# A change to a kernel

A Trainium2 kernel in raw Bass for eight cores. Each change is traced through the code before it is run; then its result is given, and at the end why.

## The inputs

From the reference program:

~~~python
D_MODEL = 1024
BATCH = 1
SEQ = 1024
DEPTH = 1
DEC_BATCH = 1
DEC_SEQ = 512
PAST_LEN = 128
GRID_W = 64
HEAD_DIM = 64
ATTN_HEADS = 8
ATTN_KV_HEADS = 2
ATTN_GROUP = ATTN_HEADS // ATTN_KV_HEADS
ATTN_WIDTH = ATTN_HEADS * HEAD_DIM
KV_WIDTH = ATTN_KV_HEADS * HEAD_DIM
Q_BLOCK = 128
ROPE_THETA = 10000.0
RWKV_HEADS = 8
RWKV_HEAD = 64
RWKV_WIDTH = RWKV_HEADS * RWKV_HEAD
DECAY_LORA = 64
AAA_LORA = 64
GATE_LORA = 128
N_DIR = 2
LNX_EPS = 64e-5
N_BRANCH = 2
D_FF = ((-(-8 * D_MODEL // 3) + 255) // 256) * 256
NORM_EPS = 1e-6
OFF_Q = 0
OFF_K = OFF_Q + ATTN_WIDTH
OFF_V = OFF_K + KV_WIDTH
OFF_R = OFF_V + KV_WIDTH
OFF_RK = OFF_R + RWKV_WIDTH
OFF_RV = OFF_RK + RWKV_WIDTH
OFF_WD = OFF_RV + RWKV_WIDTH
OFF_AD = OFF_WD + N_DIR * DECAY_LORA
OFF_GD = OFF_AD + N_DIR * AAA_LORA
OFF_GATE = OFF_GD + GATE_LORA
IN_COLS = OFF_GATE + N_BRANCH * D_MODEL
SHIFT_COLS = OFF_GATE - OFF_R
kernel_name = "hybrid_axial_gqa_rwkv7_bidir_encoder"
_drawn_inputs = setup_inputs
def setup_inputs(seed: int = 0) -> dict:
    key = jax.random.key(seed)
    ks = jax.random.split(key, 32)
    nrm = lambda k, shape, s: jax.random.normal(k, shape, jnp.float32) * s
    gain = lambda k, shape: 1.0 + 0.05 * jax.random.normal(k, shape, jnp.float32)
    L = DEPTH
    return {
        "x_prompt": nrm(ks[0], (BATCH, SEQ, D_MODEL), 1.0),
        "x_sample": nrm(ks[1], (DEC_BATCH, DEC_SEQ, D_MODEL), 1.0),
        "ln_mix_pre": gain(ks[2], (L, D_MODEL)),
        "ln_mix_post": gain(ks[3], (L, D_MODEL)),
        "ln_ffn_pre": gain(ks[4], (L, D_MODEL)),
        "ln_ffn_post": gain(ks[5], (L, D_MODEL)),
        "w_in": nrm(ks[6], (L, D_MODEL, IN_COLS), D_MODEL ** -0.5),
        "q_gain": gain(ks[7], (L, HEAD_DIM)),
        "k_gain": gain(ks[8], (L, HEAD_DIM)),
        "shift_mu": jax.random.uniform(ks[9], (L, SHIFT_COLS), jnp.float32),
        "w0": jax.random.uniform(ks[10], (L, N_DIR, RWKV_WIDTH), jnp.float32, -6.0, 0.0),
        "w_up": nrm(ks[11], (L, N_DIR, DECAY_LORA, RWKV_WIDTH), 0.5 * DECAY_LORA ** -0.5),
        "a0": nrm(ks[12], (L, N_DIR, RWKV_WIDTH), 0.2),
        "a_up": nrm(ks[13], (L, N_DIR, AAA_LORA, RWKV_WIDTH), 0.2 * AAA_LORA ** -0.5),
        "g_up": nrm(ks[14], (L, GATE_LORA, RWKV_WIDTH), GATE_LORA ** -0.5),
        "k_k": 0.85 + nrm(ks[15], (L, RWKV_WIDTH), 0.05),
        "k_a": gain(ks[16], (L, RWKV_WIDTH)),
        "r_k": nrm(ks[17], (L, RWKV_HEADS, RWKV_HEAD), 0.1),
        "lnx_w": gain(ks[18], (L, RWKV_WIDTH)),
        "lnx_b": nrm(ks[19], (L, RWKV_WIDTH), 0.01),
        "w_branch": nrm(ks[20], (L, N_BRANCH, ATTN_WIDTH, D_MODEL), ATTN_WIDTH ** -0.5),
        "w_out": nrm(ks[21], (L, D_MODEL, D_MODEL), D_MODEL ** -0.5),
        "w_ffn_in": nrm(ks[22], (L, D_MODEL, 2 * D_FF), D_MODEL ** -0.5),
        "w_ffn_out": nrm(ks[23], (L, D_FF, D_MODEL), D_FF ** -0.5),
    }
def setup_inputs(seed=0):
    import zlib
    import numpy as np
    out = dict(_drawn_inputs(seed))
    spreads = {}
    factors = {'q_gain': 8.0, 'k_gain': 8.0, 'w_up': 2.75, 'lnx_b': 26.205, 'k_k': 3.248, 'lnx_w': 3.169}
    for name, (base, spread) in spreads.items():
        noise = np.random.default_rng([zlib.crc32(name.encode()), seed]).standard_normal(out[name].shape)
        drawn = base * np.exp(spread * noise) if base else spread * noise
        out[name] = __import__('jax').numpy.asarray(drawn.astype(out[name].dtype))
    for name, factor in factors.items():
        out[name] = (out[name] * factor).astype(out[name].dtype)
    return out
~~~

## The kernel

This version passes the check below. Parts that the changes do not touch are left out, as marked.

~~~python
from contextlib import ExitStack
import numpy as np
import concourse.bass as bass
from concourse import mybir
F32 = mybir.dt.float32
F32R = mybir.dt.float32r
ALU = mybir.AluOpType
ACT = mybir.ActivationFunctionType
AX = mybir.AxisListType
P = 128
CORES = 8
D = 1024
KD = D // P
N_PROMPT, N_SAMPLE = 1024, 512
TB = 256
NB = N_PROMPT // TB
NPRE = NB - 1
PRE = NPRE * TB
N = PRE + TB
HALO = TB + 2
CB = TB // P
SLOTS_PRE = PRE // P
NCH = N // P
HD = 64
# ... lines 25 to 27 left out
WIDTH = HEADS * HD
KW = WIDTH // P
PAIRS = KW
D_FF = 2816
KF = D_FF // P
# ... lines 33 to 45 left out
class Arena:
    def __init__(self, nc, ctx, tag):
        self.nc, self.ctx, self.tag = nc, ctx, tag
    def sb(self, name, shape, dt=F32):
        return self.ctx.enter_context(self.nc.sbuf_tensor(f"{self.tag}_{name}", list(shape), dt))
    def ps(self, name, shape=(P, 512), dt=F32):
        return self.ctx.enter_context(self.nc.psum_tensor(f"{self.tag}_{name}", list(shape), dt))
def product(pe, out, w, x, kt, start=True, stop=True):
# ... lines 54 to 60 left out
        self.sem, self.at, self.ends, n = sem, {}, [], 0
# ... lines 62 to 95 left out
        self.ln = [a.sb(name, [P, KD]) for name in self.NORMS]
# ... lines 97 to 109 left out
def preparation(a, sem, kind, const, scaled, at, uT, wd_s, ad_s, gd_s, lora_ready, stored, bonus_s=None, gt_s=None, lent=None):
# ... lines 111 to 113 left out
    W = 2 * TB if OWN else PRE
    par_s, rkh_s, ka1_s, sel_s, hs_s, id_s, ones_s = (
# ... lines 116 to 122 left out
    if OWN:
        sq_s, er_s = lent["sq"], a.sb("er", [P, W])
    else:
        sq_s = kd_s
# ... lines 127 to 179 left out
        done = lambda ins, name: act_prep.done(ins, u, name)
# ... lines 181 to 191 left out
                act.wait_ge(dve_prep.sem, dve_prep.value(u - 1, "before"))
# ... lines 193 to 253 left out
        done = lambda ins, name: dve_prep.done(ins, u, name)
# ... lines 255 to 312 left out
            done(dve.tensor_tensor(sig_s[:, 0:w], cum_s[:, 0:w], sig_s[:, 0:w], ALU.subtract), "before")
# ... lines 314 to 342 left out
    def pe_piece(pe, u, piece):
        done = lambda ins, name: pe_prep.done(ins, u, name)
# ... lines 345 to 383 left out
        if piece == 10 and OWN:
            pe.wait_ge(dve_prep.sem, dve_prep.value(u, "rb"))
            act_did("g")
            done(pe.matmul(PR[:, 2 * TB:3 * TB], hs_s[:, :], sq_s[:, 0:TB], start=True, stop=True), "sumrb")
    def finished(eng):
# ... lines 389 to 395 stand in the diff
        sem = lambda name: ctx.enter_context(nc.semaphore("pr_" + name))
        QK, QUARTERS = 2, KD // 2
        BANKS = 6
        h_hi, h_lo = (a.sb(n, [P, KD, NB, HALO], F32R) for n in ("h_hi", "h_lo"))
        rms = a.sb("rms", [P, NB, HALO])
        ln_s = const.ln[0]
        mu_s, mu1, muh = (a.sb(n, [P, NB_IN]) for n in ("mu", "mu1", "muh"))
        eps_s = a.sb("eps", [P, 1])
        w_s = [a.sb(f"w{i}", [P, KD * P]) for i in range(2)]
        w_hi = [a.sb(f"whi{i}", [P, KD, P], F32R) for i in range(2)]
        w_lo = [a.sb(f"wlo{i}", [P, KD, P], F32R) for i in range(2)]
# ... lines 407 to 409 left out
        RING = 3
        sq_s = z_s[:, :, :, :].rearrange("p i g n -> p (i g n)")[:, 0:RING * QK * HALO].rearrange(
            "p (r k n) -> p r k n", r=RING, k=QK)
        u_ps = [a.ps(f"u_ps{i}") for i in range(BANKS)]
        ones_in, const_in, par_ready = sem("ones_in"), sem("const_in"), sem("par_ready")
        par_in, x_in = sem("par_in"), [sem(f"x_in{i}") for i in range(QUARTERS)]
        squares, sums, stds, rstds = sem("squares"), sem("sums"), sem("stds"), sem("rstds")
        h_hi_ready, h_lo_ready, mu_ready = sem("h_hi_ready"), sem("h_lo_ready"), sem("mu_ready")
        w_loaded = [sem(f"w_loaded{i}") for i in range(2)]
        w_hi_ready, w_lo_ready = sem("w_hi_ready"), sem("w_lo_ready")
# ... lines 420 to 425 stand in the diff
        products_to = lambda b: at_product[b, NB - 1] + 1
        split_view = lambda tile: tile[:, :].rearrange("p (k n) -> p k n", k=KD)
        z_of = lambda b: {B_WD: wd_s, B_AD: ad_s, B_K: k_att}.get(b)
        STORED = [b for b in range(NB_IN) if z_of(b) is None]
        def z_tile(b):
            tile = z_s[:, b % 2, :, :] if z_of(b) is None else z_of(b).rearrange("p (g n) -> p g n", g=NB)
            return tile[:, first(b):NB, :]
        def wait_stored(eng, b):
            eng.wait_ge(z_stored[b % 2], 16 * sum(i % 2 == b % 2 for i in STORED if i <= b))
        def wait_lora(pe):
            pe.wait_ge(const_in, const.LOADED)
            pe.wait_ge(tanh_done, 1)
            pe.wait_ge(mixed, B_AD + 1)
        pre = preparation(Arena(nc, ctx, "pp"), lambda name: ctx.enter_context(nc.semaphore("pp_" + name)), "pre",
                          const, scaled, at, uT, wd_s, ad_s, None, wait_lora, wait_stored)
        x_s = pre.work[:, 0:KD * HALO].rearrange("p (i k n) -> p i k n", i=QUARTERS, k=QK)
# ... lines 442 to 455 left out
        with nc.Block() as block:
            @block.sync
            def _(sp):
                def load(b):
                    if b >= 2:
                        sp.wait_ge(w_lo_ready, b - 1)
                    sp.dma_start(w_s[b % 2][:, :], at["w_in"][b]).then_inc(w_loaded[b % 2], 16)
                def begin(b, g):
# ... lines 464 to 469 stand in the diff
                        if b in B_Q:
                            place = uT[B_Q[0]][:, B_Q.index(b) * TB:(B_Q.index(b) + 1) * TB]
                        sp.dma_start(place, z_tile(b)).then_inc(z_stored[b % 2], 16)
                sp.dma_start(const.ones[:, :], at["ones"]).then_inc(ones_in, 16)
                for tile, src in ((ln_s, at["ln_mix_pre"]), (mu_s, at["mu"])):
                    sp.dma_start(tile[:, :], src).then_inc(par_in, 16)
                for g in range(NB):
                    for i in range(QUARTERS):
                        if g:
                            sp.wait_ge(h_lo_ready, KD * (g - 1) + QK * (i + 1))
                            sp.wait_ge(squares, QUARTERS * (g - 1) + i + 1)
                        sp.dma_start(x_s[:, i, :, :], at["xT"][g][:, i * QK:(i + 1) * QK, :]).then_inc(x_in[i], 16)
                    if g == 0:
                        load(0)
                        const.load(sp, at, const_in)
                        pre.sync_start(sp)
                load(1)
# ... lines 487 to 492 stand in the diff
                    if g == NB - 1:
                        u = u_s[b % 2][:, first(b):NB, :]
                        pool.wait_ge(u_scaled, products_to(b))
                        if b:
                            pool.wait_ge(mixed, b)
                        pool.tensor_tensor(t_s[:, first(b):NB, :], u[:, :, 0:TB], u[:, :, 2:HALO], ALU.add).then_inc(neighbours, 1)
                for g in range(NB):
                    for i in range(QUARTERS):
                        n = g * QUARTERS + i
                        pool.wait_ge(x_in[i], 16 * (g + 1))
                        if n >= RING:
                            pool.wait_ge(sums, n - RING + 1)
                        pool.tensor_tensor(sq_s[:, n % RING, :, :], x_s[:, i, :, :], x_s[:, i, :, :], ALU.mult).then_inc(squares, 1)
                walk(nothing, end, lambda u, i: pre.pool(pool, u, i))
            @block.scalar
            def _(act):
                def split(b):
# ... lines 510 to 512 left out
                    act.activation(w_hi[b % 2][:, :, :], split_view(w_s[b % 2]), ACT.Copy).then_inc(w_hi_ready, 1)
# ... lines 514 to 516 left out
                def end(b, g):
# ... lines 518 to 524 left out
                    if b == B_WD:
                        act.wait_ge(mixed, b + 1)
                        act.activation(wd_s, wd_s, ACT.Tanh).then_inc(tanh_done, 1)
                act.wait_ge(mu_ready, 1)
                for g in range(NB):
                    for i in range(QUARTERS):
                        act.wait_ge(x_in[i], 16 * (g + 1))
                        for k in range(i * QK, (i + 1) * QK):
                            act.activation(h_hi[:, k, g, :], x_s[:, i, k % QK, :], ACT.Copy, scale=ln_s[:, k:k + 1])\
                                .then_inc(h_hi_ready, 1)
                        if g == 0 and i == QUARTERS - 1:
                            split(0)
                    act.wait_ge(sums, QUARTERS * (g + 1))
                    act.activation(rms[:, g, :], pre.PR[:, g % 2 * 512:g % 2 * 512 + HALO], ACT.Sqrt, scale=1.0 / D,
                                   bias=eps_s[:, :]).then_inc(stds, 1)
                walk(begin, end, lambda u, i: pre.act(act, u, i))
            @block.vector
            def _(dve):
                def split(b):
                    dve.wait_ge(w_hi_ready, b + 1)
                    if b >= 2:
                        dve.wait_ge(product_done, products_to(b - 2))
                    dve.tensor_tensor(w_lo[b % 2][:, :, :], split_view(w_s[b % 2]), w_hi[b % 2][:, :, :].bitcast(F32),
                                      ALU.subtract).then_inc(w_lo_ready, 1)
# ... lines 549 to 588 left out
            def _(pe):
                def sum_squares(g):
                    for n in range(g * QUARTERS, (g + 1) * QUARTERS):
                        pe.wait_ge(squares, n + 1)
                        if g >= 2:
                            pe.wait_ge(stds, g - 1)
                        for k in range(QK):
                            mm = pe.matmul(pre.PR[:, g % 2 * 512:g % 2 * 512 + HALO], const.ones[:, :], sq_s[:, n % RING, k, :],
                                           start=n % QUARTERS == 0 and k == 0, stop=n % QUARTERS == QUARTERS - 1 and k == QK - 1)
                        mm.then_inc(sums, 1)
# ... lines 599 to 612 left out
def attend_and_prepare(nc, const, first_tiles, banks, begin, scaled, br_s, gt_s, wd_s, ad_s, k_att, uT, at):
    ctx = ExitStack()
    with ctx:
        a = Arena(nc, ctx, "at")
        sem = lambda name: ctx.enter_context(nc.semaphore("at_" + name))
# ... lines 618 to 632 left out
        after = 3 * TB + P
# ... lines 634 to 638 left out
        bank = lambda tile, i: tile[:, i * TG:(i + 1) * TG]
# ... lines 640 to 644 left out
        own = preparation(Arena(nc, ctx, "po"), lambda name: ctx.enter_context(nc.semaphore("po_" + name)), "own",
# ... lines 646 to 649 left out
        eps_set, squares, sums, roots, spread, norms, turned, normed = (
# ... lines 651 to 689 left out
        with nc.Block() as block:
# ... lines 691 to 717 left out
            def _(act):
                act.wait_ge(eps_set, 1)
                def attend(what, u, *i):
# ... lines 721 to 739 left out
                    if what == "shift":
                        kt = i[0]
# ... lines 742 to 817 left out
            def _(pe):
                def attend(what, u, *i):
# ... lines 820 to 873 left out
                    if what == "shift":
                        kt = i[0]
# ... lines 876 to 900 left out
NBLK = P // BLOCK
SOLVED = 2 * 4 * NBLK
AHEAD = 4
# ... lines 904 to 926 left out
def recurrence(nc, ctx, const, y_s, S_own, ring, scaled, first, banks, blocks_a, blocks_z, fetch_end, at):
    sem = lambda name: ctx.enter_context(nc.semaphore("rw_" + name))
# ... lines 929 to 946 left out
    SL, SZ = AHEAD + 3, 4
# ... lines 948 to 966 left out
    tables_in, masks_in, zeroed, entered, fetched = (
        sem(m) for m in ("tables_in", "masks_in", "zeroed", "entered", "fetched"))
# ... lines 969 to 983 left out
    both = [f"{i}{d}" for i in R2 for d in D2]
# ... lines 985 to 1007 left out
        for _, r, n in Begin.LATER:
# ... lines 1009 to 1032 left out
    def place(m, d, rr, h):
        at = ((2 * d + rr) * 2 + h) * NBLK
# ... lines 1035 to 1110 left out
        done = lambda ins, name: dve_solve.done(ins, m, name)
# ... lines 1112 to 1135 left out
    def front_products(pe, r, n):
        done = lambda ins, name: pe_front.done(ins, r, name)
        def bank_free(m):
            if r >= AHEAD and r % 2 == 0:
                pe.wait_ge(act_turn.sem, act_turn.value(r - AHEAD + 1, ("X", "bk")[m]))
# ... lines 1141 to 1168 left out
    def run():
        with ExitStack() as stage:
# ... lines 1171 to 1175 left out
            Z, X = ([a.sb(f"{m}{s}", [P, 2, 2 * P]) for s in range(SZ)] for m in "ZX")
            T = [[a.sb(f"T{i}{d}", [P, 2 * P]) for d in D2] for i in R2]
# ... lines 1178 to 1182 left out
            with nc.Block() as block:
                @block.sync
                def _(sp):
                    for d in D2:
                        sp.dma_start(level_s[:, d, :, :], at["levels"][d].rearrange("l p n -> p l n")).then_inc(tables_in, 16)
                    def scan(r, n):
                        if r == FETCH_AT and n == 0:
# ... lines 1190 to 1196 stand in the diff
                        if what == "X":
                            pool.wait_ge(z_in, 4 * 16 * (r // 2 + 1))
                            if r >= SZ:
                                pool.wait_ge(pe_scan.sem, pe_scan.value(r - SZ, "u_1"))
                            pool_turn.done(pool.tensor_tensor(
                                Z[r % SZ][:, :, :].rearrange("p d (h b i) -> p (d h) b i", h=2, i=BLOCK),
                                Zc_s[r % 2][:, :, :].unsqueeze(2).broadcast_to([P, 4, NBLK, BLOCK]),
                                same_s[:, :].rearrange("p (b i) -> p b i", i=BLOCK).unsqueeze(1)
# ... lines 1205 to 1207 left out
                def _(act):
                    def turn(r, what):
# ... lines 1210 to 1215 left out
                        if what == "X":
                            if r >= SZ:
                                act.wait_ge(dve_level.sem, dve_level.whole((r - SZ) // 2 + 1))
                            act.wait_ge(pe_turn.sem, pe_turn.value(r, "X"))
# ... lines 1220 to 1228 left out
                    def scan(r, n):
                        for d in D2:
# ... lines 1231 to 1236 left out
                            if n == 4 and goes_on(r):
                                p, s = pair_of(r, d), step_of(r)
                                act.wait_ge(pe_scan.sem, pe_scan.value(r, f"ys_{d}"))
                                for h in range(2):
                                    q = half(h)
                                    scale = scaled.between[q, p, d:d + 1] if own(r) else scaled.keep[q, p, s:s + 1]
# ... lines 1243 to 1303 left out
                def _(pe):
# ... lines 1305 to 1322 left out
                    def level(m, n, part):
                        done = lambda ins, name: pe_level.done(ins, m, name)
                        for i in R2:
                            r = 2 * m + i
                            for d in D2:
# ... lines 1328 to 1334 left out
                                        pe.wait_ge(act_turn.sem, act_turn.value(r, "X"))
# ... lines 1336 to 1350 left out
                                if part == "end":
                                    pe.wait_ge(dve_level.sem, dve_level.value(m, f"T{n}_{i}{d}"))
# ... lines 1353 to 1409 left out
FETCHED = 4
def spare_parts(spare):
    x, sq = (spare[:, i * KD * TB:(i + 1) * KD * TB].rearrange("p (k n) -> p k n", k=KD) for i in range(2))
    at = 2 * KD * TB
# ... lines 1414 to 1422 stand in the diff
    ctx = ExitStack()
    with ctx:
        a = Arena(nc, ctx, "fi")
        sem = lambda name: ctx.enter_context(nc.semaphore("fi_" + name))
        RING = FETCHED
        FFN_KT = (8, 8, KF - 16)
        J_BRANCH, J_OUT, J_FFN, J_LAST = 2 * KD, 3 * KD, 4 * KD, 4 * KD + 2 * KF
        JOBS = J_LAST + 3 * KD
        T = TB
        def kind_of(j):
            if j < J_BRANCH:
                return "gate", j // 2, j % 2, KD
            if j < J_OUT:
                return "branch", j - J_BRANCH, 0, KD
            if j < J_FFN:
                return "out", j - J_OUT, 0, KD
            if j < J_LAST:
                return "ffn_in", (j - J_FFN) // 2, (j - J_FFN) % 2, KD
            return "ffn_out", (j - J_LAST) // 3, (j - J_LAST) % 3, FFN_KT[(j - J_LAST) % 3]
        x_s, sq_s, w_s, (std, rstd, *s_s) = spare_parts(spare)
        m_s = a.sb("m", [P, KD, T])
        ln_s = const.ln
        ones_s, eps_s = const.ones, a.sb("eps", [P, 1])
        h_hi, h_lo = (a.sb(m, [P, KD, T], F32R) for m in ("h_hi", "h_lo"))
# ... lines 1447 to 1449 left out
        w_hi = [a.sb(f"whi{i}", [P, KD, P], F32R) for i in range(RING)]
        w_lo = [a.sb(f"wlo{i}", [P, KD, P], F32R) for i in range(RING)]
# ... lines 1452 to 1454 left out
        ysq_s = m_s[:, 0:CB * WIDTH // T, :].rearrange("p k n -> p (k n)")
        mean, var = a.sb("mean", [P, H2]), a.sb("var", [P, H2])
        par_s, id_s, lnx_eps = const.par, const.id, a.sb("lnx_eps", [P, 1])
        banks = [a.ps(f"b{i}") for i in range(6)]
        SUM = a.ps("sum")[:, 0:T]
        TURN = a.ps("turn")[:, 0:T]
# ... lines 1461 to 1523 stand in the diff
                    kt = kind_of(j)[3]
                    if j >= RING:
                        act.wait_ge(w_loaded[j % RING], 16 * (j // RING))
                        act.wait_ge(product_done, j - RING + 1)
                    act.activation(w_hi[j % RING][:, 0:kt, :], view(w_s[j % RING], kt), ACT.Copy).then_inc(w_hi_ready, 1)
                def root(n):
                    act.wait_ge(sums, n + 1)
                    act.activation(std[:, :], SUM, ACT.Sqrt, scale=1.0 / D, bias=eps_s[:, :]).then_inc(stds, 1)
                def high_parts(ln):
                    for k in range(KD):
                        act.activation(h_hi[:, k, :], x_s[:, k, :], ACT.Copy, scale=ln[:, k:k + 1]).then_inc(h_hi_ready, 1)
                act.wait_ge(eps_set, 1)
                split_high(0)
# ... lines 1537 to 1552 stand in the diff
                    if kind == "gate":
                        act.wait_ge(scaled_gate, j + 1)
                        act.activation(ga_s[:, i, k, :], ga_s[:, i, k, :], ACT.Sigmoid).then_inc(gate_ready, 1)
                    if kind == "branch":
                        act.wait_ge(merged, k + 1)
                        act.activation(g_hi[:, k, :], p_s[k % 2][:, :], ACT.Copy).then_inc(g_hi_ready, 1)
                    if kind == "ffn_in" and i == 0:
                        act.wait_ge(inner_scaled, 2 * k + 1)
                        act.activation(s_s[k % 2][:, :], s_s[k % 2][:, :], ACT.Silu).then_inc(silu_ready, 1)
                    if kind == "ffn_in" and i == 1:
                        act.wait_ge(inner, k + 1)
# ... lines 1564 to 1581 stand in the diff
                dve.memset(eps_s[:, :], EPS).then_inc(eps_set, 1)
                y = y_s[:, :, :].rearrange("p c (h n) -> p (c h) n", n=HD)
                over = lambda s: s[:, :].unsqueeze(2).broadcast_to([P, H2, HD])
                def centre_y():
                    dve.tensor_reduce(mean[:, :], y, AX.X, ALU.add).then_inc(stat, 1)
                    dve.wait_ge(stat, 1)
# ... lines 1588 to 1597 stand in the diff
                    dve.tensor_tensor(y, y, over(var), ALU.mult).then_inc(stat, 1)
                def branch(b):
                    dve.wait_ge(turned, b + 1)
                    o = br_s[:, KW + b, :]
                    dve.scalar_tensor_tensor(out=o, in0=TURN, scalar=par_s[:, LN_W, b:b + 1],
                                             in1=o, op0=ALU.mult, op1=ALU.add).then_inc(mixed, 1)
                    dve.wait_ge(mixed, b + 1)
                    ins = dve.scalar_tensor_tensor(out=o, in0=o, scalar=par_s[:, LN_B, b:b + 1],
                                                   in1=gt_s[:, b, :], op0=ALU.add, op1=ALU.mult)
# ... lines 1607 to 1646 stand in the diff
                        dve.wait_ge(br_hi_ready, 1)
                        dve.tensor_tensor(br_lo[:, :, :], br_s[:, :, :], br_hi[:, :, :].bitcast(F32), ALU.subtract)\
                            .then_inc(br_lo_ready, 1)
                    if kind == "branch":
# ... lines 1651 to 1656 left out
                        ins.then_inc(gated, 1)
                        dve.wait_ge(gated, k + 1)
                        dve.tensor_tensor(p_s[k % 2][:, :], p_s[k % 2][:, :], q_s[k % 2][:, :], ALU.add).then_inc(merged, 1)
                        dve.wait_ge(g_hi_ready, k + 1)
                        dve.tensor_tensor(g_lo[:, k, :], p_s[k % 2][:, :], g_hi[:, k, :].bitcast(F32), ALU.subtract)\
# ... lines 1662 to 1668 stand in the diff
                            dve.wait_ge(inner, k - 1)
                        dve.tensor_tensor((s_s, q_s)[i][k % 2][:, :], inner_ps(k, i), rstd[:, :], ALU.mult).then_inc(inner_scaled, 1)
                    if kind == "ffn_in" and i == 1:
                        dve.wait_ge(silu_ready, k + 1)
                        dve.wait_ge(inner_scaled, 2 * k + 2)
                        dve.tensor_tensor(p_s[k % 2][:, :], s_s[k % 2][:, :], q_s[k % 2][:, :], ALU.mult).then_inc(inner, 1)
# ... lines 1675 to 1695 stand in the diff
                    def part(out, w0, n, xs, x0=0, **flags):
                        return product(pe, out, (lambda k: whi[:, w0 + k, :], lambda k: wlo[:, w0 + k, :]),
                                       tuple((lambda k, x=x: x[:, x0 + k, :]) for x in xs), n, **flags)
                    def part_as_ready(out, xs, ready, before=0):
                        for k in range(KD):
# ... lines 1701 to 1707 stand in the diff
                        if j == 0:
                            mm = part_as_ready(gate_ps(k, i), (h_hi, h_lo), h_lo_ready)
                        else:
                            mm = part(gate_ps(k, i), 0, KD, (h_hi, h_lo))
                    elif kind == "branch":
# ... lines 1713 to 1715 left out
                        if k >= 6:
                            pe.wait_ge(gated, k - 5)
# ... lines 1718 to 1727 stand in the diff
                            mm = part(out_ps(k), 0, KD, (g_hi, g_lo))
                    elif kind == "ffn_in":
                        if k >= 3:
                            pe.wait_ge(inner_scaled, 2 * (k - 3) + i + 1)
                        if j == J_FFN:
                            mm = part_as_ready(inner_ps(k, i), (h_hi, h_lo), h_lo_ready, KD)
                        else:
                            mm = part(inner_ps(k, i), 0, KD, (h_hi, h_lo))
                    else:
# ... lines 1737 to 1748 stand in the diff
                            pe.wait_ge(mixed, b)
                        else:
                            pe.wait_ge(stat, 6)
                        for c in range(CB):
# ... lines 1753 to 1763 stand in the diff
def columns(v):
    return np.ascontiguousarray(v.reshape(-1, P).T)
class Share:
    def __init__(self, core):
        self.prompt = core < NB
# ... lines 1769 to 1771 left out
        before = [(b, False) for b in range(self.block)]
        after = [(b, True) for b in range(n_blocks - 1, self.block, -1)]
# ... lines 1774 to 1862 left out
    for core in range(CORES):
# ... lines 1864 to 1875 left out
    return maps
def build(nc, shapes):
# ... lines 1878 to 1883 stand in the diff
    with nc.sbuf_tensor("branches", [P, 2 * KW, TB], F32) as br_s, nc.sbuf_tensor("rw_gate", [P, KW, TB], F32) as gt_s, \
            nc.sbuf_tensor("y", [P, CB, WIDTH], F32) as y_s, nc.sbuf_tensor("spare", [P, PAIRS * 3 * PRE], F32) as spare, \
            ExitStack() as always:
        const = Constants(Arena(nc, always, "co"))
        with ExitStack() as ctx:
            scaled = Scaled(Arena(nc, ctx, "sc"), spare)
            with nc.sbuf_tensor("states", [P, PAIRS, 2, P], F32) as states, nc.sbuf_tensor("ring", [P, 2, 4 * P], F32) as ring:
# ... lines 1891 to 1903 stand in the diff
def kernel(**inputs):
    import concourse.bacc as bacc
# ... lines 1906 to 1912 left out
~~~

## The check

Each version is built for the chip and then run in the instruction-level simulator with its race detector on. The run must end, and the outputs must be finite and agree with the reference within bounds. A version can fail by a data race, a semaphore race, a deadlock, NaN or inf, wrong values, a read of memory that it has not written, or a refusal by the build. The simulator fills memory that was never written with NaN and refuses most reads of bytes that still belong to an earlier tile.

## Change 1, to the kernel above

~~~diff
--- before.py
+++ after.py
@@ -389,7 +389,7 @@
         for s in (dve_prep, act_prep, pool_prep, pe_prep):
             eng.wait_ge(s.sem, s.whole(NU))
     return Preparation((sync_piece, pool_piece, act_piece, dve_piece, pe_piece), sync_start, finished, PR, work)
-def project(nc, const, uT, scaled, wd_s, ad_s, k_att, br_s, gt_s, at):
+def project(nc, const, uT, rstd_own, scaled, wd_s, ad_s, k_att, br_s, gt_s, at):
     ctx = ExitStack()
     with ctx:
         a = Arena(nc, ctx, "pr")
@@ -420,6 +420,7 @@
         product_done, u_scaled, neighbours, middles, mixed = (
             sem(m) for m in ("product_done", "u_scaled", "neighbours", "middles", "mixed"))
         tanh_done, z_stored = sem("tanh_done"), [sem(f"z_stored{i}") for i in range(2)]
+        rstd_stored = sem("rstd_stored")
         first = lambda b: NPRE if b in OWN_BLOCKS else 0
         PRODUCTS = [(b, g) for b in range(NB_IN) for g in range(first(b), NB)]
         at_product = {bg: i for i, bg in enumerate(PRODUCTS)}
@@ -464,6 +465,9 @@
                     if g == first(b) and b + 2 < NB_IN:
                         load(b + 2)
                 def end(b, g):
+                    if b == 0 and g == NB - 1:
+                        sp.wait_ge(rstds, NB)
+                        sp.dma_start(rstd_own, rms[:, NB - 1, 1:TB + 1]).then_inc(rstd_stored, 16)
                     if g == NB - 1 and z_of(b) is None:
                         sp.wait_ge(mixed, b + 1)
                         place = uT[b][:, first(b) * TB:N]
@@ -487,6 +491,7 @@
                 walk(begin, end, lambda u, i: pre.sync(sp, u, i))
                 for i in range(2):
                     wait_stored(sp, max(b for b in STORED if b % 2 == i))
+                sp.wait_ge(rstd_stored, 16)
             @block.gpsimd
             def _(pool):
                 def end(b, g):
@@ -1190,7 +1195,7 @@
                             sp.wait_ge(pe_scan.sem, pe_scan.whole(PP * SLOTS_PRE))
                             fetch_end(sp, fetched)
                     walk(lambda r, n: send_front(sp, r, n), lambda m, part: send_solution(sp, m, part), nothing, nothing, scan)
-                    sp.wait_ge(fetched, 16 * (1 + FETCHED))
+                    sp.wait_ge(fetched, 16 * (2 + FETCHED))
                 @block.gpsimd
                 def _(pool):
                     def turn(r, what):
@@ -1414,9 +1419,10 @@
     w = [spare[:, at + i * KD * P:at + (i + 1) * KD * P] for i in range(FETCHED)]
     at += FETCHED * KD * P
     return x, sq, w, [spare[:, at + i * TB:at + (i + 1) * TB] for i in range(4)]
-def fetch(sp, spare, at, fetched):
-    x, _, w, _ = spare_parts(spare)
+def fetch(sp, spare, at, rstd_own, fetched):
+    x, _, w, (_, rstd, *_) = spare_parts(spare)
     sp.dma_start(x, at["xT_own"]).then_inc(fetched, 16)
+    sp.dma_start(rstd, rstd_own).then_inc(fetched, 16)
     for j, tile in enumerate(w):
         sp.dma_start(tile, at["w_rest"][j]).then_inc(fetched, 16)
 def finish(nc, yT, br_s, y_s, gt_s, spare, weights, const):
@@ -1461,63 +1467,43 @@
         gate_ps = lambda k, i: banks[(2 * k + i) % 6][:, 0:T]
         branch_ps = lambda k, b: banks[k % 6][:, b * T:(b + 1) * T]
         inner_ps = lambda k, i: banks[k % 3 * 2 + i][:, 0:T]
-        out_ps = lambda k: banks[2 + k % 3][:, 0:T]
+        out_ps = lambda k: banks[2 + k % 4][:, k // 4 * T:(k // 4 + 1) * T]
         eps_set = sem("eps_set")
-        squares, sums, stds, rstds = sem("squares"), sem("sums"), sem("stds"), sem("rstds")
+        squares, gathered, sums, stds, rstds = (sem(n) for n in ("squares", "gathered", "sums", "stds", "rstds"))
         h_hi_ready, h_lo_ready = sem("h_hi_ready"), sem("h_lo_ready")
         stat, y_squares, y_stds, turned, mixed, br_ready = (
             sem(n) for n in ("stat", "y_squares", "y_stds", "turned", "mixed", "br_ready"))
         br_hi_ready, br_lo_ready = sem("br_hi_ready"), sem("br_lo_ready")
         w_loaded = [sem(f"w_loaded{i}") for i in range(RING)]
         w_hi_ready, w_lo_ready, product_done = sem("w_hi_ready"), sem("w_lo_ready"), sem("product_done")
+        OUT, X2, FFN = range(3)
         scaled_gate, gate_ready, gated, merged, g_hi_ready, g_lo_ready = (
             sem(n) for n in ("scaled_gate", "gate_ready", "gated", "merged", "g_hi_ready", "g_lo_ready"))
-        out_copied, scaled, x2_early, x2_late = (sem(n) for n in ("out_copied", "scaled", "x2_early", "x2_late"))
+        scaled, added = sem("scaled"), sem("added")
         inner_scaled, silu_ready, inner, f_hi_ready, f_lo_ready = (
             sem(n) for n in ("inner_scaled", "silu_ready", "inner", "f_hi_ready", "f_lo_ready"))
         y_stored = sem("y_stored")
-        POOL_LOW = lambda j: j % 3 != 0
-        low_of = [sem("low_pool"), sem("low_dve")]
-        low_count = [[sum(POOL_LOW(i) == (e == 0) for i in range(j + 1)) for j in range(JOBS)] for e in range(2)]
-        def wait_low(eng, j):
-            e = 0 if POOL_LOW(j) else 1
-            eng.wait_ge(low_of[e], low_count[e][j])
         AHEAD = 3
         view = lambda tile, kt: tile[:, 0:kt * P].rearrange("p (k n) -> p k n", k=kt)
         QUARTERS = 4
         of = lambda q: slice(q * KD // QUARTERS, (q + 1) * KD // QUARTERS)
-        def add(eng, q, ready):
-            eng.tensor_tensor(x_s[:, of(q), :], x_s[:, of(q), :], m_s[:, of(q), :], ALU.add).then_inc(ready, 1)
-        def wait_x2(eng, n, q):
-            early = q < QUARTERS // 2
-            eng.wait_ge(x2_early if early else x2_late, n * QUARTERS // 2 + q % (QUARTERS // 2) + 1)
         with nc.Block() as block:
             @block.sync
             def _(sp):
                 for j in range(RING, JOBS):
                     kt = kind_of(j)[3]
-                    wait_low(sp, j - RING)
+                    sp.wait_ge(w_lo_ready, j - RING + 1)
                     sp.dma_start(w_s[j % RING][:, 0:kt * P], weights[j][:, 0:kt * P]).then_inc(w_loaded[j % RING], 16)
-                for q in (0, 2, 1, 3):
-                    wait_x2(sp, 1, q)
+                for q in range(QUARTERS):
+                    sp.wait_ge(added, KD + (q + 1) * KD // QUARTERS)
                     sp.dma_start(yT[:, of(q), :], x_s[:, of(q), :]).then_inc(y_stored, 16)
                 sp.wait_ge(y_stored, 16 * QUARTERS)
-            def split_low(eng, j):
-                kt = kind_of(j)[3]
-                eng.wait_ge(w_hi_ready, j + 1)
-                eng.tensor_tensor(w_lo[j % RING][:, 0:kt, :], view(w_s[j % RING], kt),
-                                  w_hi[j % RING][:, 0:kt, :].bitcast(F32), ALU.subtract)\
-                    .then_inc(low_of[0 if POOL_LOW(j) else 1], 1)
             @block.gpsimd
             def _(pool):
-                for j in range(JOBS):
-                    if POOL_LOW(j):
-                        split_low(pool, j)
-                    if j in (J_FFN - 1, JOBS - 1):
-                        n = 0 if j < J_FFN else 1
-                        for q in range(QUARTERS // 2):
-                            pool.wait_ge(scaled, QUARTERS * n + q + 1)
-                            add(pool, q, x2_early)
+                for n in range(2):
+                    for k in range(KD):
+                        pool.wait_ge(scaled, KD * n + k + 1)
+                        pool.tensor_tensor(x_s[:, k, :], x_s[:, k, :], m_s[:, k, :], ALU.add).then_inc(added, 1)
             @block.scalar
             def _(act):
                 def split_high(j):
@@ -1537,16 +1523,15 @@
                 high_parts(ln_s[0])
                 for j in range(1, AHEAD):
                     split_high(j)
-                act.activation(sq_s[:, :, :], x_s[:, :, :], ACT.Square).then_inc(squares, 1)
-                root(0)
                 act.wait_ge(stat, 3)
                 act.activation(ysq_s, y_s[:, :, :].rearrange("p c n -> p (c n)"), ACT.Square).then_inc(y_squares, 1)
-                act.wait_ge(stat, 4)
-                act.activation(var[:, :], var[:, :], ACT.Sqrt, scale=1.0 / HD, bias=lnx_eps[:, :]).then_inc(y_stds, 1)
                 for j in range(JOBS):
                     kind, k, i, _kt = kind_of(j)
                     if j + AHEAD < JOBS:
                         split_high(j + AHEAD)
+                    if j == 1:
+                        act.wait_ge(stat, 4)
+                        act.activation(var[:, :], var[:, :], ACT.Sqrt, scale=1.0 / HD, bias=lnx_eps[:, :]).then_inc(y_stds, 1)
                     if j == J_BRANCH - 3:
                         act.wait_ge(br_ready, 1)
                         act.activation(br_hi[:, :, :], br_s[:, :, :], ACT.Copy).then_inc(br_hi_ready, 1)
@@ -1564,18 +1549,16 @@
                         act.activation(f_hi[:, k, :], p_s[k % 2][:, :], ACT.Copy).then_inc(f_hi_ready, 1)
                     if kind == "out" or kind == "ffn_out" and i == 2:
                         act.wait_ge(product_done, j + 1)
-                        act.activation(m_s[:, k, :], out_ps(k), ACT.Copy, scale=ln_s[1 if kind == "out" else 3][:, k:k + 1])\
-                            .then_inc(out_copied, 1)
                         act.activation(sq_s[:, k, :], out_ps(k), ACT.Square).then_inc(squares, 1)
                     if j == J_FFN - 1:
-                        root(1)
+                        root(OUT)
                         for k in range(KD):
-                            wait_x2(act, 0, k * QUARTERS // KD)
+                            act.wait_ge(added, k + 1)
                             act.activation(h_hi[:, k, :], x_s[:, k, :], ACT.Copy, scale=ln_s[2][:, k:k + 1]).then_inc(h_hi_ready, 1)
                         act.activation(sq_s[:, :, :], x_s[:, :, :], ACT.Square).then_inc(squares, 1)
-                        root(2)
+                        root(X2)
                     if j == JOBS - 1:
-                        root(3)
+                        root(FFN)
             @block.vector
             def _(dve):
                 dve.memset(lnx_eps[:, :], LNX_EPS)
@@ -1588,10 +1571,11 @@
                     dve.tensor_scalar(mean[:, :], mean[:, :], 1.0 / HD, None, ALU.mult).then_inc(stat, 1)
                     dve.wait_ge(stat, 2)
                     dve.tensor_tensor(y, y, over(mean), ALU.subtract).then_inc(stat, 1)
-                def norm_y():
+                def vary_y():
                     dve.wait_ge(y_squares, 1)
                     dve.tensor_reduce(var[:, :], ysq_s.rearrange("p (h n) -> p h n", n=HD), AX.X, ALU.add)\
                         .then_inc(stat, 1)
+                def norm_y():
                     dve.wait_ge(y_stds, 1)
                     dve.reciprocal(var[:, :], var[:, :]).then_inc(stat, 1)
                     dve.wait_ge(stat, 5)
@@ -1607,40 +1591,45 @@
                     if b == KW - 1:
                         ins.then_inc(br_ready, 1)
                 def low(j):
-                    if j < JOBS and not POOL_LOW(j):
-                        split_low(dve, j)
+                    if j < JOBS:
+                        kt = kind_of(j)[3]
+                        dve.wait_ge(w_hi_ready, j + 1)
+                        dve.tensor_tensor(w_lo[j % RING][:, 0:kt, :], view(w_s[j % RING], kt),
+                                          w_hi[j % RING][:, 0:kt, :].bitcast(F32), ALU.subtract).then_inc(w_lo_ready, 1)
                 def invert(n):
                     dve.wait_ge(stds, n + 1)
                     dve.reciprocal(rstd[:, :], std[:, :]).then_inc(rstds, 1)
                     dve.wait_ge(rstds, n + 1)
-                def low_parts(n, ln):
-                    for k in range(KD):
-                        dve.wait_ge(h_hi_ready, KD * n + k + 1)
-                        dve.scalar_tensor_tensor(out=h_lo[:, k, :], in0=x_s[:, k, :], scalar=ln[:, k:k + 1],
-                                                 in1=h_hi[:, k, :].bitcast(F32), op0=ALU.mult, op1=ALU.subtract)\
-                            .then_inc(h_lo_ready, 1)
-                def add_normed(n):
-                    invert(2 * n + 1)
-                    dve.wait_ge(out_copied, KD * (n + 1))
-                    for q in range(QUARTERS):
-                        dve.tensor_tensor(m_s[:, of(q), :], m_s[:, of(q), :],
-                                          rstd[:, :].unsqueeze(1).broadcast_to([P, KD // QUARTERS, T]), ALU.mult).then_inc(scaled, 1)
-                    for q in range(QUARTERS // 2, QUARTERS):
-                        dve.wait_ge(scaled, QUARTERS * n + q + 1)
-                        add(dve, q, x2_late)
+                def low_part(n, ln, k):
+                    dve.wait_ge(h_hi_ready, KD * n + k + 1)
+                    dve.scalar_tensor_tensor(out=h_lo[:, k, :], in0=x_s[:, k, :], scalar=ln[:, k:k + 1],
+                                             in1=h_hi[:, k, :].bitcast(F32), op0=ALU.mult, op1=ALU.subtract)\
+                        .then_inc(h_lo_ready, 1)
+                def gather(n, k):
+                    dve.wait_ge(squares, n * (KD + 1) + k + 1)
+                    if k:
+                        if k > 1:
+                            dve.wait_ge(gathered, n * KD + k - 1)
+                        dve.tensor_tensor(sq_s[:, 0, :], sq_s[:, 0, :], sq_s[:, k, :], ALU.add).then_inc(gathered, 1)
+                def scale(n, k):
+                    dve.scalar_tensor_tensor(out=m_s[:, k, :], in0=out_ps(k), scalar=ln_s[2 * n + 1][:, k:k + 1], in1=rstd[:, :],
+                                             op0=ALU.mult, op1=ALU.mult).then_inc(scaled, 1)
                 low(0)
-                low_parts(0, ln_s[0])
-                for j in range(1, AHEAD):
-                    low(j)
+                for k in range(KD):
+                    low_part(0, ln_s[0], k)
+                low(1)
                 centre_y()
-                invert(0)
-                norm_y()
+                low(2)
                 for j in range(JOBS):
                     kind, k, i, _kt = kind_of(j)
                     low(j + AHEAD)
                     if kind == "gate":
                         dve.wait_ge(product_done, j + 1)
                         dve.tensor_tensor(ga_s[:, i, k, :], gate_ps(k, i), rstd[:, :], ALU.mult).then_inc(scaled_gate, 1)
+                    if j == 0:
+                        vary_y()
+                    if j == 1:
+                        norm_y()
                     if kind == "gate" and 4 <= j < 4 + KW:
                         branch(j - 4)
                     if j == J_BRANCH - 3:
@@ -1662,7 +1651,7 @@
                             .then_inc(g_lo_ready, 1)
                     if kind == "ffn_in":
                         if j == J_FFN:
-                            invert(2)
+                            invert(X2)
                         dve.wait_ge(product_done, j + 1)
                         if k >= 2:
                             dve.wait_ge(f_lo_ready, k - 1)
@@ -1675,21 +1664,32 @@
                         dve.wait_ge(f_hi_ready, k + 1)
                         dve.tensor_tensor(f_lo[:, k, :], p_s[k % 2][:, :], f_hi[:, k, :].bitcast(F32), ALU.subtract)\
                             .then_inc(f_lo_ready, 1)
+                    if kind == "out":
+                        gather(0, k)
+                    if kind == "ffn_out" and i == 2:
+                        gather(1, k)
                     if j == J_FFN - 1:
-                        add_normed(0)
-                        low_parts(1, ln_s[2])
+                        invert(OUT)
+                        LEAD = 4
+                        for k in range(KD + LEAD):
+                            if k < KD:
+                                scale(0, k)
+                            if k >= LEAD:
+                                low_part(1, ln_s[2], k - LEAD)
+                        dve.wait_ge(squares, KD + 1)
+                        dve.tensor_reduce(m_s[:, 0, :], sq_s[:, :, :].rearrange("p k n -> p n k"), AX.X, ALU.add)\
+                            .then_inc(gathered, 1)
                     if j == JOBS - 1:
-                        add_normed(1)
+                        invert(FFN)
+                        for k in range(KD):
+                            scale(1, k)
             @block.tensor
             def _(pe):
-                def sum_squares(n, per_block):
-                    done = (0, 1, KD + 1, KD + 2)[n]
+                def sum_squares(n):
+                    pe.wait_ge(gathered, (KD - 1, KD, 2 * KD - 1)[n])
                     if n:
                         pe.wait_ge(stds, n)
-                    for k in range(KD):
-                        pe.wait_ge(squares, done + (k + 1 if per_block else 1))
-                        mm = pe.matmul(SUM, ones_s[:, :], sq_s[:, k, :], start=k == 0, stop=k == KD - 1)
-                    mm.then_inc(sums, 1)
+                    pe.matmul(SUM, ones_s[:, :], (m_s if n == X2 else sq_s)[:, 0, :], start=True, stop=True).then_inc(sums, 1)
                 for j in range(JOBS):
                     kind, k, i, kt = kind_of(j)
                     whi, wlo = w_hi[j % RING], w_lo[j % RING]
@@ -1701,7 +1701,7 @@
                             pe.wait_ge(ready, before + k + 1)
                             mm = part(out, k, 1, xs, k, start=k == 0, stop=k == KD - 1)
                         return mm
-                    wait_low(pe, j)
+                    pe.wait_ge(w_lo_ready, j + 1)
                     if kind == "gate":
                         if j >= 6:
                             pe.wait_ge(scaled_gate, j - 5)
@@ -1718,10 +1718,10 @@
                         for b in range(2):
                             mm = part(branch_ps(k, b), b * KW, KW, (br_hi, br_lo), b * KW)
                     elif kind == "out":
-                        if k >= 3:
-                            pe.wait_ge(squares, 1 + k - 2)
+                        if k < 4:
+                            pe.wait_ge(gated, k + 3)
                         else:
-                            pe.wait_ge(gated, k + 3)
+                            pe.wait_ge(squares, k - 3)
                         if k == 0:
                             mm = part_as_ready(out_ps(k), (g_hi, g_lo), g_lo_ready)
                         else:
@@ -1737,12 +1737,10 @@
                         if k == 0:
                             pe.wait_ge(f_lo_ready, 8 * i + kt)
                             pe.wait_ge(inner_scaled, 2 * (KF - 1))
-                        if i == 0 and k >= 3:
-                            pe.wait_ge(squares, KD + 2 + k - 2)
+                        if i == 0 and k >= 4:
+                            pe.wait_ge(squares, KD + 1 + k - 3)
                         mm = part(out_ps(k), 0, kt, (f_hi, f_lo), 8 * i, start=i == 0, stop=i == 2)
                     mm.then_inc(product_done, 1)
-                    if j == 0:
-                        sum_squares(0, False)
                     if 3 <= j < 3 + KW:
                         b = j - 3
                         if b:
@@ -1753,11 +1751,11 @@
                             mm = pe.transpose(TURN[:, c * P:(c + 1) * P], y_s[:, c, b * P:(b + 1) * P], id_s[:, :])
                         mm.then_inc(turned, 1)
                     if j == J_FFN - 1:
-                        sum_squares(1, True)
+                        sum_squares(OUT)
                     if j == J_FFN:
-                        sum_squares(2, False)
+                        sum_squares(X2)
                     if j == JOBS - 1:
-                        sum_squares(3, True)
+                        sum_squares(FFN)
 def blocks(w):
     k, c = w.shape
     return np.ascontiguousarray(w.reshape(k // P, P, c // P, P).transpose(2, 1, 0, 3)).reshape(c // P, P, k)
@@ -1878,6 +1876,7 @@
     at = {n: nc.dram_tensor(n, shape, F32, kind="ExternalInput").ap() for n, shape in shapes.items()}
     yT = nc.dram_tensor("yT", (P, KD, TB), F32, kind="ExternalOutput").ap()
     uT = nc.dram_tensor("uT", [NB_IN, P, N], F32, kind="Internal").ap()
+    rstd_own = nc.dram_tensor("rstd_own", [P, TB], F32, kind="Internal").ap()
     rounds = PAIRS // 2 * SLOTS_PRE + PAIRS * CB
     blocks_a = nc.dram_tensor("blocks_a", [rounds, NBLK * (BLOCK * 4 * P + BLOCK)], F32, kind="Internal").ap()
     blocks_z = nc.dram_tensor("blocks_z", [rounds // 2, 2, 2, 2, NBLK, BLOCK * BLOCK], F32, kind="Internal").ap()
@@ -1891,13 +1890,13 @@
                 ad_s = states[:, :, :, :].rearrange("p a d n -> p (a d n)")
                 wd_s = y_s[:, :, :].rearrange("p c n -> p (c n)")
                 k_att = ring[:, :, :].rearrange("p d n -> p (d n)")
-                project(nc, const, uT, scaled, wd_s, ad_s, k_att, br_s, gt_s, at)
+                project(nc, const, uT, rstd_own, scaled, wd_s, ad_s, k_att, br_s, gt_s, at)
                 with ExitStack() as own:
                     scaled.add_own(Arena(nc, own, "so"))
                     first = First(Arena(nc, own, "rf"))
                     banks = own.enter_context(nc.psum_tensor("rw_FR", [P, 8 * P], F32))
                     begin, go_on = recurrence(nc, own, const, y_s, states, ring, scaled, first, banks, blocks_a, blocks_z,
-                                              lambda sp, fetched: fetch(sp, spare, at, fetched), at)
+                                              lambda sp, fetched: fetch(sp, spare, at, rstd_own, fetched), at)
                     attend_and_prepare(nc, const, first, banks, begin, scaled, br_s, gt_s, wd_s, ad_s, k_att, uT, at)
                     go_on()
         finish(nc, yT, br_s, y_s, gt_s, spare, at["w_rest"], const)
~~~

### Trace

1. Hunks in order.
- `project` gains `rstd_own`, a semaphore `rstd_stored`, and a DMA of `rms[:, NB - 1, 1:TB + 1]` to DRAM with a closing wait.
- `recurrence`: the wait on `fetched` goes from 16*(1+4) to 16*(2+4).
- `fetch` adds a DMA of `rstd_own` into the `rstd` quarter of `spare`.
- `finish`: `out_ps` uses banks 2..5 in two halves. `gathered` and `added` appear; the Pool/DVE split of the low parts and the early/late x2 semaphores go.
- Pool now adds per k. ACT loses the m_s copy and the first root; the var root moves to j = 1.
- DVE gains `vary_y`, `gather`, `scale` and a `tensor_reduce` into `m_s[:, 0, :]`.
- PE sums with one matmul per norm, and its out and ffn_out waits change.
- `build` makes `rstd_own` [P, TB] and passes it on.

2. Store of rstd. HALO is 258, so 1:257 is the 256 centre columns of group 3, the own block (N = PRE + TB). SP waits `rstds >= 4`, then issues. By then SP has issued every x load and w load 0, which the statistics need. Does `rms` hold the reciprocal, and does each group add one to `rstds`? The DVE lines are left out; ACT prints `rms[:, g, :]` as the Sqrt output, and no other rstd tile is printed, so in-place inversion fits but is not shown. `sp.wait_ge(rstd_stored, 16)` has the bytes landed before the block ends. The later read in `fetch` is also issued from SP, so the full count stands ahead of it, which is the ordering the Trainium skill's DMA page asks for.

3. The landing place. `spare` has 4*3*768 = 9216 floats: x 0..2048, sq 2048..4096, w 4096..8192, then four of 256, so std is 8192..8448 and rstd 8448..8704. It fits. Could `Scaled` still be reading 8448 onward? `fetch_end` runs after `pe_scan.whole(PP * SLOTS_PRE)`, the same gate as for w tiles reaching 8192. The layout inside `Scaled` is left out, so a last reader on another engine is not excluded by print. The count is x + rstd + 4 w = 6, so 96 matches 16*(2+4). Only the full total is waited for, so sharing one semaphore is sound here.

4. First trips of `finish`. DVE: low(0), eight `low_part`, low(1), `centre_y` (stat 1, 2, 3), low(2). ACT: split_high(0), eight high parts, split_high(1), (2), stat >= 3, ysq, then at j=0 split_high(3).
- DVE j=0: low(3) needs w_hi 4, given by ACT j=0. Then product_done 1, scaled_gate 1, `vary_y` on y_squares 1, stat 4.
- ACT j=1: split_high(4) needs product_done 1 and w_loaded[0] 16. SP's load 4 needs w_lo_ready 1, already given. Then stat 4, Sqrt, y_stds.
- DVE j=1: low(4), gate 1, `norm_y` to stat 6. PE first needs stat 6 at j=3.

No cycle. The gate's `rstd` comes from step 3's DMA, behind the `fetched` wait.

5. Low parts all on DVE. Does low(4) overwrite `w_lo[0]` while PE reads it? It waits w_hi 5, and `act.wait_ge(product_done, j - RING + 1)` stands before that increment. SP's refill of `w_s` waits `w_lo_ready`, which follows both the high and the low read.

6. Banks in out. Branch k uses bank k%6. Out k=0 takes bank 2 half 0 after gated 3 (branch 2 read); k=3 takes bank 5 after gated 6. k=4 takes bank 2 half 1 after squares 1, when ACT's read of k=0 is over; k=7 takes bank 5 after squares 4. While PE writes k=4, ACT can be on k=1..3 in banks 3..5. Does start=True on k=4 spoil k=0? The Trainium skill's PSUM page says `first_mm` clears bits over the bank, not data, and group k=0 is complete by then. Its value stays for `scale`.

7. Gather. Squares run 1..8 in out, since the first whole-x square is gone. k=1 waits squares 2, gathered becomes 1; k=2 waits gathered 1; k=7 waits 6 and makes 7. PE's OUT waits KD-1 = 7. sums 1, stds 1, rstds 1 match `invert(0)`. The `gathered` waits also cover the DVE read-after-write on `sq_s[:, 0]`, which the VectorE page says issue order alone would not make safe.

8. Scale and addition. `scale(0, k)` has one PSUM tensor, SBUF `rstd` and a [P,1] scalar, all starting at partition 0: legal. Pool waits scaled k+1, adds, added k+1; ACT waits that, writes h_hi, h_hi_ready 9+k; DVE's low_part k waits 9+k. LEAD=4: scale 0..4 precede low_part 0, and scale 7 precedes low_part 3. Low parts need only scales already issued, so no deadlock.

Might PE overwrite banks 2..5 while `scale` reads? J_FFN writes bank 0, and its last piece waits h_lo_ready 16, behind added 8 and scaled 8. Bank 2 is first written at J_FFN+2.

9. X2. ACT's whole square follows eight `added` waits and gives squares 9. DVE waits KD+1 = 9, so Pool's reads of `m_s[:, 0]` are over when the reduce writes it. The reduce view is [P, 256, 8], output [P, 256]; gathered 8. PE waits KD = 8 and stds 1, then reads `m_s[:, 0]`. DVE's invert(X2) at J_FFN waits stds 2. DVE low(J_FFN+3) comes before that and needs ACT past root(X2), which needs PE's J_FFN product; that product needs w_lo J_FFN+1 and h_lo 16, both issued one DVE trip earlier. It resolves.

10. ffn_out. inner_scaled 42 covers k up to 20, so banks 2..5 are read; k=21 sits in banks 0 and 1. k=4, i=0 waits squares 9+1 = 10, which is ffn_out k=0; k=7 waits 13. Gather n=1: k=1 waits squares 11, gathered 9; k=2 waits 9; k=7 makes 15 = 2*KD-1. stds 2 guards SUM. `scale(1, 0)` rewrites `m_s[:, 0]` only after invert(FFN), well past PE's read.

11. Output. Quarter q waits added 8 + 2(q+1): 10, 12, 14, 16, matching two blocks each. One Pool engine increments `added`, and a higher total cannot precede an earlier block's completion, since each Q7 core runs in order. Each removed name (`wait_low`, `add`, `wait_x2`, `x2_early`, `out_copied`) has its printed uses removed too.

12. Forecast: every count, bank and chain printed closes, so the version should pass. The riskiest new access is the rstd load into `spare` at 8448, closed in print by the `pe_scan.whole(PP * SLOTS_PRE)` wait; unseen are the layout of `Scaled` and the inversion of `rms`. If it failed, a race there or wrong gate values would come first.

Verdict before the run: it passes the check (chance of passing: 84 in 100).

### Result

The version passed the check.

## Why change 1 passed

A near version failed with a data race:

~~~text
PsumBankConflict: PSUM bank conflict (core 0): Activation READ(fi_b2) and the earlier PE WRITE(fi_b2) both use PSUM bank 2, partitions 0-31, and nothing orders them: the earlier instruction is PE instruction #3658 and engine Activation is only synchronized with PE instructions through #3640.
Prior Instruction I-10309 :  PE Matmult out=[dt.float32@fi_b2_set+256:[[512, 128], [1, 256]]] in=[dt.float32r@fi_g_lo_set+1280:[[2048, 128], [1, 256]], dt.float32r@fi_whi1_set+640:[[1024, 128], [1, 128]]] start_tensor_calc=False stop_tensor_calc=False tile_size=(128, 128) tile_position=(0, 0) 
[cut]
~~~

From that version to this one:

~~~diff
--- before.py
+++ after.py
@@ -1468,5 +1468,5 @@
         branch_ps = lambda k, b: banks[k % 6][:, b * T:(b + 1) * T]
         inner_ps = lambda k, i: banks[k % 3 * 2 + i][:, 0:T]
-        out_ps = lambda k: banks[2 + k // 2][:, k % 2 * T:(k % 2 + 1) * T]
+        out_ps = lambda k: banks[2 + k % 4][:, k // 4 * T:(k // 4 + 1) * T]
         eps_set = sem("eps_set")
         squares, gathered, sums, stds, rstds = (sem(n) for n in ("squares", "gathered", "sums", "stds", "rstds"))
@@ -1719,5 +1719,8 @@
                             mm = part(branch_ps(k, b), b * KW, KW, (br_hi, br_lo), b * KW)
                     elif kind == "out":
-                        pe.wait_ge(gated, k // 2 + 3)
+                        if k < 4:
+                            pe.wait_ge(gated, k + 3)
+                        else:
+                            pe.wait_ge(squares, k - 3)
                         if k == 0:
                             mm = part_as_ready(out_ps(k), (g_hi, g_lo), g_lo_ready)
@@ -1735,4 +1738,6 @@
                             pe.wait_ge(f_lo_ready, 8 * i + kt)
                             pe.wait_ge(inner_scaled, 2 * (KF - 1))
+                        if i == 0 and k >= 4:
+                            pe.wait_ge(squares, KD + 1 + k - 3)
                         mm = part(out_ps(k), 0, kt, (f_hi, f_lo), 8 * i, start=i == 0, stop=i == 2)
                     mm.then_inc(product_done, 1)
~~~

The easiest place to break is the reuse of banks 2 to 5 by the output products. Eight 256-column results share four 512-column banks, and ACT squares each result while PE writes the next.

In the near version `out_ps` was `banks[2 + k // 2]`, so results 0 and 1 both lay in bank 2, and for the bank PE waited only for `gated`. In the message, PE writes `fi_b2_set+256` from `fi_g_lo_set+1280` and `fi_whi1_set+640`. That is the second half of bank 2, contraction block 5, weight slot 1: job 25, result k=1. The Activation read is the Square of result 0: no other Activation line of `finish` reads these banks, and the Square of result 1 would have waited for job 25. ACT had waited only for `product_done` of result 0 (`j + 1`), so it was ordered only through #3640, not with #3658.

Now `banks[2 + k % 4]` puts neighbouring results in different banks, and `pe.wait_ge(squares, k - 3)` holds result k until result k-4 has been squared. In the last phase `pe.wait_ge(squares, KD + 1 + k - 3)` does the same: 10 for k=4, 13 for k=7.

The rule is in the message and on the Trainium skill's PSUM page: two engines on one bank and quadrant need ordering, whatever the columns. On a chip the near version could collide (not run).

The trace in hindsight. The forecast was right. Step 6 decided it, with step 10 for the last phase: bank by bank, result 4 takes bank 2 after squares 1 and result 7 takes bank 5 after squares 4.

Step 9, "both issued one DVE trip earlier", is false: `low(j + AHEAD)` issues low(J_FFN) in trip J_FFN-3; only the last `low_part` is in trip J_FFN-1. Its conclusion holds.

Step 12, "closed in print by the `pe_scan.whole(PP * SLOTS_PRE)` wait", is false: that line waits only for the PE scan's count, and the print does not show that this covers other engines' reads of `Scaled`, which step 3 itself left open. Its riskiest access is also misplaced: the near version broke in the output banks.

Steps 2 and 3 rested on left-out lines, the `rms` inversion and the `Scaled` layout. The pass settles both for the simulator.

To carry over. When results are packed two to a PSUM bank, list for each result which engine still reads the other half; a product must wait for that read, or that read for the product, even though the columns are disjoint. Placing consecutive results in different banks lets that wait refer to an older result.
